# Expert phase: new homes for the staging and combine buffers, and a two-step return of the scattered expert rows with reworked ordering and row sums

A Trainium2 kernel in Tile, reviewed for correctness before it was run.

## The reference

~~~python
import math
import jax, jax.numpy as jnp
from jax import lax
import numpy as np
D_MODEL = 1024
BATCH = 1
SEQ = 512
DEPTH = 1
HEAD_DIM = 64
RWKV_WIDTH = D_MODEL // 2
MOBA_WIDTH = D_MODEL - RWKV_WIDTH
RWKV_HEADS = RWKV_WIDTH // HEAD_DIM
MOBA_HEADS = MOBA_WIDTH // HEAD_DIM
DECAY_RANK = 32
AAA_RANK = 32
GATE_RANK = 96
GN_EPS = 64e-5
L2_EPS = 1e-12
MOBA_BLOCK = 256
MOBA_TOPK = 3
Q_CHUNK = 128
N_GROUPS = 4
EXPERTS_PER_GROUP = 8
D_EXPERT = 256
EXPERT_TOPK = 2
LN_EPS = 1e-5
DEEPNORM_ALPHA = float((2 * DEPTH) ** 0.25)
DEEPNORM_BETA = float((8 * DEPTH) ** -0.25)
NEG_INF = -1e30
RWKV_SPLITS = (RWKV_WIDTH, RWKV_WIDTH, RWKV_WIDTH, DECAY_RANK, AAA_RANK, GATE_RANK)
MOBA_SPLITS = (MOBA_WIDTH, MOBA_WIDTH, MOBA_WIDTH)
RWKV_COLS = sum(RWKV_SPLITS)
IN_COLS = RWKV_COLS + sum(MOBA_SPLITS)
kernel_name = "rwkv7_moba_hier_moe_deepnorm"
def _split(p, sizes):
    idx = [int(i) for i in np.cumsum(sizes)[:-1]]
    return jnp.split(p, idx, axis=-1)
def _layer_norm(x, g, b):
    xf = x.astype(jnp.float32)
    mu = jnp.mean(xf, axis=-1, keepdims=True)
    var = jnp.mean(jnp.square(xf - mu), axis=-1, keepdims=True)
    y = (xf - mu) * lax.rsqrt(var + LN_EPS) * g.astype(jnp.float32) + b.astype(jnp.float32)
    return y.astype(x.dtype)
def _rwkv7_group(p_r, p_k, p_v, p_wd, p_ad, p_gd, w0, w_lora_up, a0, a_lora_up,
                 g_lora_up, k_k, k_a, r_k, gn_w, gn_b):
    f32 = jnp.float32
    B, T, C = p_r.shape
    H, N = RWKV_HEADS, HEAD_DIM
    r, k, v = p_r.astype(f32), p_k.astype(f32), p_v.astype(f32)
    w_log = -jax.nn.softplus(-(w0.astype(f32) + jnp.tanh(p_wd.astype(f32)) @ w_lora_up.astype(f32))) - 0.5
    decay = jnp.exp(-jnp.exp(w_log))
    a = jax.nn.sigmoid(a0.astype(f32) + p_ad.astype(f32) @ a_lora_up.astype(f32))
    g = jax.nn.sigmoid(p_gd.astype(f32)) @ g_lora_up.astype(f32)
    kk = (k * k_k.astype(f32)).reshape(B, T, H, N)
    kk = kk / jnp.maximum(jnp.linalg.norm(kk, axis=-1, keepdims=True), L2_EPS)
    k = k * (1.0 + (a - 1.0) * k_a.astype(f32))
    hd = lambda t: t.reshape(B, T, H, N)
    r_h, w_h, k_h, v_h, a_h = hd(r), hd(decay), hd(k), hd(v), hd(a)
    seq = tuple(t.transpose(1, 0, 2, 3) for t in (r_h, w_h, k_h, v_h, -kk, kk * a_h))
    def step(S, inp):
        rt, wt, kt, vt, at, bt = inp
        sa = jnp.einsum('bhij,bhj->bhi', S, at)
        S = S * wt[:, :, None, :] + sa[..., None] * bt[:, :, None, :] + vt[..., None] * kt[:, :, None, :]
        yt = jnp.einsum('bhij,bhj->bhi', S, rt)
        return S, yt
    S0 = jnp.zeros((B, H, N, N), f32)
    _, y = lax.scan(step, S0, seq)
    y = y.transpose(1, 0, 2, 3)
    mu = jnp.mean(y, axis=-1, keepdims=True)
    var = jnp.mean(jnp.square(y - mu), axis=-1, keepdims=True)
    y = ((y - mu) * lax.rsqrt(var + GN_EPS)).reshape(B, T, C) * gn_w.astype(f32) + gn_b.astype(f32)
    bonus = jnp.sum(r_h * k_h * r_k.astype(f32), axis=-1, keepdims=True) * v_h
    y = (y + bonus.reshape(B, T, C)) * g
    return y.astype(p_r.dtype)
def _moba_group(p_q, p_k, p_v):
    f32 = jnp.float32
    B, T, _ = p_q.shape
    H, Dh, L = MOBA_HEADS, HEAD_DIM, MOBA_BLOCK
    NB = T // L
    NC = T // Q_CHUNK
    K_EFF = min(MOBA_TOPK, NB)
    scale = 1.0 / math.sqrt(Dh)
    q = p_q.reshape(B, T, H, Dh).transpose(0, 2, 1, 3)
    Kb = p_k.reshape(B, T, H, Dh).transpose(0, 2, 1, 3).reshape(B, H, NB, L, Dh)
    Vb = p_v.reshape(B, T, H, Dh).transpose(0, 2, 1, 3).reshape(B, H, NB, L, Dh)
    kmean = jnp.mean(Kb.astype(f32), axis=3)
    slopes = 2.0 ** (-8.0 * (jnp.arange(H, dtype=f32) + 1.0) / H)
    gather = jax.vmap(jax.vmap(lambda kb, i: kb[i]))
    def chunk(c):
        start = c * Q_CHUNK
        q_c = lax.dynamic_slice_in_dim(q, start, Q_CHUNK, axis=2)
        t_pos = start + jnp.arange(Q_CHUNK)
        blk = start // L
        gate = jnp.einsum('bhcd,bhnd->bhcn', q_c.astype(f32), kmean)
        gate = jnp.where(jnp.arange(NB) < blk, gate, NEG_INF)
        _, idx = lax.top_k(gate, K_EFF)
        valid = jnp.arange(K_EFF) < blk
        K_sel = gather(Kb, idx)
        V_sel = gather(Vb, idx)
        s_sel = jnp.einsum('bhcd,bhckld->bhckl', q_c, K_sel).astype(f32) * scale
        key_pos = idx[..., None] * L + jnp.arange(L)
        dist = (t_pos[None, None, :, None, None] - key_pos).astype(f32)
        s_sel = s_sel - slopes[None, :, None, None, None] * dist
        s_sel = jnp.where(valid[None, None, None, :, None], s_sel, NEG_INF)
        s_sel = s_sel.reshape(B, H, Q_CHUNK, K_EFF * L)
        K_own = lax.dynamic_index_in_dim(Kb, blk, axis=2, keepdims=False)
        V_own = lax.dynamic_index_in_dim(Vb, blk, axis=2, keepdims=False)
        own_pos = blk * L + jnp.arange(L)
        d_own = (t_pos[:, None] - own_pos[None, :]).astype(f32)
        s_own = jnp.einsum('bhcd,bhld->bhcl', q_c, K_own).astype(f32) * scale
        s_own = s_own - slopes[None, :, None, None] * d_own[None, None]
        s_own = jnp.where((d_own >= 0)[None, None], s_own, NEG_INF)
        p = jax.nn.softmax(jnp.concatenate([s_sel, s_own], axis=-1), axis=-1)
        p_sel = p[..., :K_EFF * L].reshape(B, H, Q_CHUNK, K_EFF, L).astype(V_sel.dtype)
        p_own = p[..., K_EFF * L:].astype(V_own.dtype)
        out = (jnp.einsum('bhckl,bhckld->bhcd', p_sel, V_sel)
               + jnp.einsum('bhcl,bhld->bhcd', p_own, V_own))
        return out
    out = lax.map(chunk, jnp.arange(NC))
    out = out.transpose(1, 0, 3, 2, 4).reshape(B, T, H * Dh)
    return out
def _hier_moe(h, w_group, b_group, w_expert, b_expert, w1_exp, w3_exp, w2_exp):
    f32 = jnp.float32
    B, T, D = h.shape
    tok = h.reshape(B * T, D)
    g_logits = (tok @ w_group).astype(f32) + b_group.astype(f32)
    g_prob = jax.nn.softmax(g_logits, axis=-1)
    p_g, g_idx = lax.top_k(g_prob, 1)
    g_onehot = jax.nn.one_hot(g_idx[:, 0], N_GROUPS, dtype=f32)
    e_logits = ((tok @ w_expert).astype(f32) + b_expert.astype(f32)).reshape(-1, N_GROUPS, EXPERTS_PER_GROUP)
    e_in_group = jnp.einsum('ng,nge->ne', g_onehot, e_logits)
    e_prob = jax.nn.softmax(e_in_group, axis=-1)
    e_val, e_idx = lax.top_k(e_prob, EXPERT_TOPK)
    e_w = e_val / jnp.sum(e_val, axis=-1, keepdims=True) * p_g
    within = jnp.sum(jax.nn.one_hot(e_idx, EXPERTS_PER_GROUP, dtype=f32) * e_w[..., None], axis=1)
    gates = g_onehot[:, :, None] * within[:, None, :]
    gates = gates.astype(tok.dtype)
    out = jnp.zeros_like(tok)
    for gi in range(N_GROUPS):
        hid = jax.nn.silu(jnp.einsum('nd,edf->nef', tok, w1_exp[gi])) * jnp.einsum('nd,edf->nef', tok, w3_exp[gi])
        out = out + jnp.einsum('nef,efd->nd', hid * gates[:, gi, :, None], w2_exp[gi])
    return out.reshape(B, T, D)
def setup_inputs(seed: int = 0) -> dict:
    key = jax.random.key(seed)
    ks = jax.random.split(key, 32)
    f32 = jnp.float32
    D = D_MODEL
    nrm = lambda k, shape, s: jax.random.normal(k, shape, f32) * s
    return {
        "x": nrm(ks[0], (BATCH, SEQ, D), 1.0),
        "w_in": nrm(ks[1], (D, IN_COLS), D ** -0.5),
        "mu_shift": jax.random.uniform(ks[2], (RWKV_COLS,), f32),
        "w0": nrm(ks[3], (RWKV_WIDTH,), 0.5),
        "w_lora_up": nrm(ks[4], (DECAY_RANK, RWKV_WIDTH), 0.1 * DECAY_RANK ** -0.5),
        "a0": nrm(ks[5], (RWKV_WIDTH,), 0.1),
        "a_lora_up": nrm(ks[6], (AAA_RANK, RWKV_WIDTH), 0.1 * AAA_RANK ** -0.5),
        "g_lora_up": nrm(ks[7], (GATE_RANK, RWKV_WIDTH), GATE_RANK ** -0.5),
        "k_k": 0.85 + nrm(ks[8], (RWKV_WIDTH,), 0.05),
        "k_a": 1.0 + nrm(ks[9], (RWKV_WIDTH,), 0.05),
        "r_k": nrm(ks[10], (RWKV_HEADS, HEAD_DIM), 0.1),
        "gn_w": 1.0 + nrm(ks[11], (RWKV_WIDTH,), 0.01),
        "gn_b": nrm(ks[12], (RWKV_WIDTH,), 0.01),
        "w_out": nrm(ks[13], (D, D), DEEPNORM_BETA * D ** -0.5),
        "ln1_g": 1.0 + nrm(ks[14], (D,), 0.01),
        "ln1_b": nrm(ks[15], (D,), 0.01),
        "w_group": nrm(ks[16], (D, N_GROUPS), D ** -0.5),
        "b_group": nrm(ks[17], (N_GROUPS,), 0.01),
        "w_expert": nrm(ks[18], (D, N_GROUPS * EXPERTS_PER_GROUP), D ** -0.5),
        "b_expert": nrm(ks[19], (N_GROUPS * EXPERTS_PER_GROUP,), 0.01),
        "w1_exp": nrm(ks[20], (N_GROUPS, EXPERTS_PER_GROUP, D, D_EXPERT), D ** -0.5),
        "w3_exp": nrm(ks[21], (N_GROUPS, EXPERTS_PER_GROUP, D, D_EXPERT), D ** -0.5),
        "w2_exp": nrm(ks[22], (N_GROUPS, EXPERTS_PER_GROUP, D_EXPERT, D), DEEPNORM_BETA * D_EXPERT ** -0.5),
        "ln2_g": 1.0 + nrm(ks[23], (D,), 0.01),
        "ln2_b": nrm(ks[24], (D,), 0.01),
    }
def reference(x, w_in, mu_shift, w0, w_lora_up, a0, a_lora_up, g_lora_up, k_k, k_a, r_k,
              gn_w, gn_b, w_out, ln1_g, ln1_b, w_group, b_group, w_expert, b_expert,
              w1_exp, w3_exp, w2_exp, ln2_g, ln2_b):
    h = x
    for _ in range(DEPTH):
        p = h @ w_in
        p_rwkv, p_moba = p[..., :RWKV_COLS], p[..., RWKV_COLS:]
        p_prev = jnp.pad(p_rwkv[:, :-1], ((0, 0), (1, 0), (0, 0)))
        p_rwkv = p_rwkv + (p_prev - p_rwkv) * mu_shift
        p_r, p_k, p_v, p_wd, p_ad, p_gd = _split(p_rwkv, RWKV_SPLITS)
        y_a = _rwkv7_group(p_r, p_k, p_v, p_wd, p_ad, p_gd, w0, w_lora_up, a0, a_lora_up,
                           g_lora_up, k_k, k_a, r_k, gn_w, gn_b)
        q_m, k_m, v_m = _split(p_moba, MOBA_SPLITS)
        y_b = _moba_group(q_m, k_m, v_m)
        mix = jnp.concatenate([y_a, y_b.astype(y_a.dtype)], axis=-1) @ w_out
        h = _layer_norm(DEEPNORM_ALPHA * h + mix, ln1_g, ln1_b)
        ffn = _hier_moe(h, w_group, b_group, w_expert, b_expert, w1_exp, w3_exp, w2_exp)
        h = _layer_norm(DEEPNORM_ALPHA * h + ffn, ln2_g, ln2_b)
    return h
_drawn_inputs = setup_inputs
def setup_inputs(seed=0):
    import zlib
    import numpy as np
    out = dict(_drawn_inputs(seed))
    spreads = {}
    factors = {'w_lora_up': 8.0,
     'a0': 3.434,
     'a_lora_up': 4.569,
     'k_k': 8.0,
     'k_a': 3.345,
     'gn_w': 8.0,
     'gn_b': 8.0,
     'ln1_g': 3.723,
     'ln1_b': 3.895,
     'b_group': 8.0,
     'b_expert': 6.824,
     'ln2_g': 5.815,
     'ln2_b': 5.697}
    for name, (base, spread) in spreads.items():
        noise = np.random.default_rng([zlib.crc32(name.encode()), seed]).standard_normal(out[name].shape)
        drawn = base * np.exp(spread * noise) if base else spread * noise
        out[name] = __import__('jax').numpy.asarray(drawn.astype(out[name].dtype))
    for name, factor in factors.items():
        out[name] = (out[name] * factor).astype(out[name].dtype)
    return out
~~~

## The kernel before

This version passed the check below.

Parts that the change does not touch are left out, as marked.

~~~python
from contextlib import ExitStack
import numpy as np
import concourse.bass as bass
import concourse.tile as tile
from concourse import mybir
from concourse._compat import with_exitstack
F32 = mybir.dt.float32
F32R = mybir.dt.float32r
BF = mybir.dt.bfloat16
I32 = mybir.dt.int32
AF = mybir.ActivationFunctionType
OP = mybir.AluOpType
AX = mybir.AxisListType
ALPHA = float(2.0 ** 0.25)
NEGC = float(np.exp(-0.5))
NE = 32
CAP = 64
BASE = 7416
XW = 2784
EARLY = [
    ("tri", 130), ("bdone", 128), ("i64", 64), ("m16d", 64), ("minc", 64),
    ("mstr", 128), ("m16", 128), ("m32", 128), ("d16", 16), ("bm16", 8), ("hsel", 4),
]
LATE = [("ident", 128), ("iota512", 512)]
MID = [("cen", 128), ("qs", 4), ("nsig", 8), ("tie", 8), ("idc", 8), ("iota64", 64), ("tris", 128)]
# ... lines 26 to 62 left out
PC = {n: i for i, n in enumerate(
    ["muG"] + [f"mu{q}{hp}" for hp in range(4) for q in "KRV"] + ["muA"]
    + [f"{q}{hp}" for q in ("kk", "ka", "rk", "a0", "gw", "gb") for hp in range(4)])}
NPC = len(PC)
# ... lines 67 to 114 left out
class InOrder:
    def __init__(self, engine, after):
        self.engine, self.after, self.last = engine, after, None
    def __getattr__(self, name):
# ... lines 119 to 142 left out
IOTA = sum(w for n, w in MID[:[n for n, _ in MID].index("iota64")])
U32 = mybir.dt.uint32
@with_exitstack
def layer(ctx: ExitStack, tc: tile.TileContext, xT, xt, wb, wad, pc, wla, al, gl, cst, cst2, cst3, abias, wout,
          lnp, lnt, wr, br, wex, out):
    nc = tc.nc
    PE, V, S, P, SP = nc.tensor, nc.vector, nc.scalar, nc.gpsimd, nc.sync
    pool = ctx.enter_context(tc.tile_pool(name="sb", bufs=1))
    pps = ctx.enter_context(tc.tile_pool(name="ps", bufs=1, space=bass.MemoryType.PSUM))
    pdr = ctx.enter_context(tc.tile_pool(name="dr", bufs=1, space=bass.MemoryType.DRAM))
    base = Arena(pool.tile([128, BASE], F32, name="base"), BASE)
    B = [pps.tile([128, 512], F32, name=f"bank{i}") for i in range(8)]
    hdram = pdr.tile([512, 1024], F32, name="hdram")
    ydram = pdr.tile([1024, 1024], F32, name="ydram")
    rot, serial = {}, {}
    def area(tag, dt=F32):
        n = {"a": 4096, "b": 2048, "x": XW}[tag[0]]
        k = serial[tag] = serial.get(tag, 0) + 1
        return Arena(pool.tile([128, n], dt, name=f"{tag}_{k}", tag=tag, bufs=1), n)
# ... lines 162 to 168 left out
    def after(ins, first, why):
        tc.add_manual_dep(ins.ins, first.ins.name, mybir.DependencyInfo(
            mybir.DependencyClass.NoSync, mybir.DependencyReason.DATA), reason=why)
    strict = [False]
    def inorder(ins):
        if last[1] is not None:
            after(ins, last[1], "order")
# ... lines 176 to 178 left out
        return ins
    def mm(o, l, r, start=True, stop=True):
        return inorder(PE.matmul(o, l, r, start=start, stop=stop, skip_group_check=True))
    def tp(o, i):
        return inorder(PE.transpose(o, i, late("ident")))
    def bc(ap, n):
        return ap[:, None, :].to_broadcast([128, n, ap.shape[1]])
    def rsqrt(out, y, x, t, alone=False):
        V.tensor_scalar(t.bitcast(I32), x.bitcast(I32), 1, None, op0=OP.logical_shift_right)
        V.tensor_scalar(y.bitcast(I32), t.bitcast(I32), -1.0, float(0x5F3759DF), op0=OP.mult, op1=OP.add)
# ... lines 189 to 201 left out
    CE, CL, CM = (sum(w for _, w in q) for q in (EARLY, LATE, MID))
    HB = T(4096)
    Cl = T(CL)
    IDX, IDY, GT, NX, SUM, LNT = T(32), T(16), T(16), T(8), T(8), T(16)
# ... lines 206 to 211 left out
    A = {i: area(f"a{i}", F32R if i in (0, 1) else F32) for i in range(7)}
    BB = {i: area(f"b{i}", F32R if i < 2 else F32) for i in range(7)}
    XA = area("x")
# ... lines 215 to 259 left out
    PB = (0, 1)
    LB = (2, 3)
# ... lines 262 to 317 left out
    CH = [(T(128), T(128)) for _ in range(2)]
    vt = T(2048, BB[6])
    slots = [(T(1536, A[4]), T(1024, A[4]), T(512, A[4])), (T(1536, BB[4]), T(1024, A[4]), T(512, BB[4]))]
    PRI = {"ga2": 200, "ga1": -50}
# ... lines 322 to 405 left out
    QK = {}
    VF = T(512, XA)
# ... lines 408 to 452 left out
    def pre(hp, W, RB):
        d = st[hp]
        AR, BK = v3(d["AR"].f, 8), v3(d["BK"].f, 8)
        BD = [T(1024, *W) for _ in range(2)]
# ... lines 457 to 521 left out
        for g in range(2):
            cs = slice(4 * g, 4 * g + 4)
            Z, X, Y, WB = T(512, *W), T(512, *W), T(512, *W), T(1024, *W)
# ... lines 525 to 567 left out
    def chain(hp, cb):
        d = st[hp]
        qg, oh = v3(d["AR"].f, 8), v3(d["BK"].f, 8)
        Y = yo[hp]
        ST, SB_ = CH[hp % 2]
# ... lines 573 to 589 left out
    def gnorm(hp, GB):
        d = st[hp]
        Y = yo[hp]
# ... lines 593 to 615 left out
    RB = (4, 5, 6)
    CB_, GB = (7,), (7,)
    W = (A[6], BB[3], BB[5], H0, A[2])
# ... lines 619 to 626 left out
    FO, GO, PO, CO = 200, 0, 100, 0
# ... lines 628 to 642 left out
    HT = T(1024)
    A[2], A[4], A[6] = (area(f"a{j}", F32R) for j in (2, 4, 6))
    BB[3], BB[5] = area("b3", F32R), area("b5", F32R)
    SC = [[T(512, A[3]) for _ in range(2)] for _ in range(2)]
    PT = [T(512, A[3]) for _ in range(2)]
    DT = T(512, A[3])
    SP.dma_start(DT.f, abias)
    YB = [[(T(128, A[6]), T(128, A[6])) for _ in range(3)] for _ in range(4)]
    WO = [(T(1024, A[2], A[4]), T(1024, A[2], A[4])) for _ in range(4)]
# ... lines 652 to 654 left out
    def split_o(f):
        hi, lo = WO[f]
        S.activation(hi.f, RO[f % 3].f, AF.Copy)
        V.tensor_tensor(lo.f, RO[f % 3].f, hi.g, op=OP.subtract)
        if f + 3 < 8:
            load_o(f + 3)
    def oproj(ps, fs, yy, ns):
        for f in fs:
            y_h, y_l = yy(f)
            first, last = f == fs[0], f == fs[-1]
            mm(ps, y_h, WO[f][0].f[:, ns], start=first, stop=False)
            mm(ps, y_h, WO[f][1].f[:, ns], start=False, stop=False)
            mm(ps, y_l, WO[f][0].f[:, ns], start=False, stop=last)
    def opa(i):
        for n in range(2):
            ps = bank(OB)
            ns = slice(512 * n, 512 * n + 512)
            oproj(ps, range(4), lambda f: (yh[f].f[:, 128 * i:128 * i + 128], yl[f].f[:, 128 * i:128 * i + 128]), ns)
            V.scalar_tensor_tensor(hb[:, i, ns], hb[:, i, ns], ALPHA, ps, op0=OP.mult, op1=OP.add)
    def opb(i, fs, sums, ns_=range(2)):
        for n in ns_:
            ps = bank(OPB)
            ns = slice(512 * n, 512 * n + 512)
            oproj(ps, fs, lambda f: [t.f for t in YB[i][f - 4]], ns)
            V.scalar_tensor_tensor(hb[:, i, ns], hb[:, i, ns], 1.0, ps, op0=OP.mult, op1=OP.add,
                                   accum_out=SUM.f[:, 2 * i + n:2 * i + n + 1] if sums and i else None)
            if sums and i == 0:
                V.bn_stats(ST0.f[:, 6 * n:6 * n + 6], hb[:, 0, ns])
    OB, OPB, RKB = (0, 1, 5), (0, 5), 6
    RO = [T(1024, XA, BB[4]) for _ in range(3)]
# ... lines 685 to 696 left out
    for f in range(4):
        S.activation(yh[f].f, yo[f], AF.Copy)
        V.tensor_tensor(yl[f].f, yo[f], yh[f].g, op=OP.subtract)
    for i in range(3, -1, -1):
        SP.dma_start(hb[:, i, :], xt[:, 1024 * i:1024 * i + 1024])
    att(1)
    for i in range(3, -1, -1):
        opa(i)
    at()
    A[2], A[4] = area("a2", F32R), area("a4", F32R)
    WO += [(T(1024, A[j]), T(1024, A[k])) for j, k in ((2, 2), (2, 2), (4, 6), (4, 4))]
    for i in range(4):
        YB[i].append((T(128, A[4]), T(128, A[4])))
    split_some(range(4, 8))
    att(2)
# ... lines 712 to 714 left out
    SGL = T(36)
# ... lines 716 to 731 left out
    SA, SB = [0, 1, 5, 2, 6, 3, 4], [0, 1, 2, 3, 5, 4]
    wa_, wb_ = {}, {}
    HV = 4
    LQ = 15
    HP = 1
    def load_a(e, ids, eng=SP):
        if e < len(ids):
            wa_[e] = area(f"a{ids[e]}").t
            return eng.dma_start(wa_[e], wex[e, :, 0:4096])
        wa_[e] = wa_[e - len(ids)]
        return eng.dma_start(wa_[e], wex[e, :, 0:4096])
    def load_pair(e, n):
        for j in (e, e + 1):
            wa_[j] = wa_[j - n] if n else area(f"a{SA[j % len(SA)]}").t
        for q in range(0, 4096, 4096 // HV):
            for j in (e, e + 1):
                SP.dma_start(wa_[j][:, q:q + 4096 // HV], wex[j, :, q:q + 4096 // HV])
    def load_b(e, ids, eng=SP):
        wb_[e] = area(f"b{ids[e % len(ids)]}").t
        return eng.dma_start(wb_[e], wex[e, :, 4096:6144])
    load_b(0, SB)
    load_b(1, SB)
    load_b(2, SB)
    load_a(0, SA)
    load_b(3, SB)
    load_a(1, SA)
    load_b(4, SB)
    load_b(5, SB)
    LNP = T(2048, area("b6"))
    for j in range(2):
# ... lines 762 to 764 left out
    XA = area("x")
    SMs = [T(248, XA), T(248, XA), T(248, XA), T(248)]
    SHR = T(120, XA)
    RR, ST0, JK = T(304, XA), T(16, XA), T(1024, XA)
    OHt, OHP = [Part(JK, 256 * i, 256) for i in range(4)], [T(128, XA) for _ in range(4)]
    rrs = [RR.f[:, 76 * i:76 * i + 76] for i in range(4)]
    so = [0, 0]
# ... lines 772 to 775 left out
    def moments(i):
# ... lines 777 to 781 left out
        else:
            V.tensor_scalar(neg, SUM.f[:, 2 * i:2 * i + 1], SUM.f[:, 2 * i + 1:2 * i + 2], -1.0 / 1024, op0=OP.add, op1=OP.mult)
            S.activation(JK.b[:, 0:1024], hb[:, i, :], AF.Square, bias=neg, accum_out=var)
            V.tensor_scalar(x[:, 0:1], var, 1024e-5, None, op0=OP.add)
        V.tensor_scalar(y[:, 0:1].bitcast(I32), x[:, 0:1].bitcast(I32), -0.5, float(0x5F3759DF), op0=OP.mult, op1=OP.add)
# ... lines 787 to 799 left out
    rdram = pdr.tile([128, 304], F32, name="rdram")
    def slots_of(i, rr, buf, iota):
        oh_ = buf.b
        ins = V.tensor_tensor(v3(oh_, 8), iota[:, None, :].to_broadcast([128, 8, 64]),
                              rr[:, 0:8, None].to_broadcast([128, 8, 64]), op=OP.is_equal)
        if placed[0] is not None:
            after(ins, placed[0], "order")
        for q in range(4):
            for j in range(2):
                ins = mm(tab[:, 4 * q:4 * q + 4], oh_[:, 128 * q:128 * q + 128], v3(rr.bitcast(BF)[:, 16:24], 4)[:, :, j],
                         start=(i == 3 and q == 0 and j == 0), stop=(i == 0 and j == 1))
        return ins
    def gates_of(i, rr, buf, first):
        for q in range(4):
            after(mm(tab[:, 16 + 32 * q:48 + 32 * q], buf.b[:, 128 * q:128 * q + 128], rr.bitcast(BF)[:, 24 + 32 * q:56 + 32 * q],
                     start=False, stop=(i == 0)), first, "order")
    def read_rows():
        t = v3(tab[:, 0:16], 4)
        V.tensor_scalar(idi.rearrange("p (g q) -> p q g", g=4), t, 4096.0, None, op0=OP.add)
        V.tensor_scalar(idf.rearrange("p (g q) -> p q g", g=4), t, 4096.0, None, op0=OP.add)
    def read_gates(places=False):
        for e in range(2):
            q = slice(64 * e, 64 * e + 64)
            t = tab[q, 16:144].rearrange("p (q g e j) -> p q g e j", q=4, g=4, e=2)
            V.tensor_reduce(GT.f[q].rearrange("p (g q) -> p q g", g=4), t[:, :, :, e, 0:3], axis=AX.X, op=OP.add)
            if places:
                V.scalar_tensor_tensor(IDY.i[q].rearrange("p (g q) -> p q g", g=4), idf[q].rearrange("p (g q) -> p q g", g=4), 2.0,
                                       t[:, :, :, e, 3], op0=OP.mult, op1=OP.add)
    def turned(i, n):
        pt = B[TB[i][n]]
        for k in range(4):
            tp(v3(pt, 4)[:, k, :], hb[:, i, 512 * n + 128 * k:512 * n + 128 * k + 128])
        S.activation(HT.f[:, 512 * n:512 * n + 512], pt, AF.Copy)
    def logits(i, lg):
        pl = B[7]
# ... lines 835 to 840 left out
    def norm1(i, neg, y):
        h = hb[:, i, :]
        nb = small(4)[:, 0:1]
        V.tensor_tensor(nb, neg, y, op=OP.mult)
        for n in range(2):
            ns = slice(512 * n, 512 * n + 512)
            if i == 0 and n == 1:
                V.tensor_scalar(h[:, ns], h[:, ns], neg, y, op0=OP.add, op1=OP.mult)
            else:
                S.activation(h[:, ns], h[:, ns], AF.Identity, bias=nb, scale=y)
        SP.dma_start(hdram[128 * i:128 * i + 128, :], h)
    def rows0(i):
        h = hb[:, i, :]
        for n in range(2):
            for k in range(4):
                mm(XB[n][:, 128 * k:128 * k + 128], h[:, 512 * n + 128 * k:512 * n + 128 * k + 128], OHP[i].f,
                   start=(i == 3 and k == 0), stop=(i == 0))
        if i == 0:
            for n in range(2):
                gained(n, XB[n], HT)
    def gained(n, ps, dst):
        for k in range(4):
            d, c = dst.f[:, 512 * n + 128 * k:512 * n + 128 * k + 128], 4 * n + k
            src, g, b = ps[:, 128 * k:128 * k + 128], LNT.f[:, c:c + 1], LNT.f[:, 8 + c:9 + c]
            if k % 2:
                V.tensor_scalar(d, src, g, b, op0=OP.mult, op1=OP.add)
            else:
                S.activation(d, src, AF.Identity, bias=b, scale=g)
    def gains1(i, engines, wait=True, halves=range(2)):
        h = hb[:, i, :]
        for n in halves:
            ns = slice(512 * n, 512 * n + 512)
            E = engines[n]
            ins = E.tensor_tensor(h[:, ns], h[:, ns], LNP.f[:, ns], op=OP.mult)
            if E is V and wait:
                after(ins, placed[0], "order")
            if E is P:
                after(ins, g1, "order")
            E.tensor_tensor(h[:, ns], h[:, ns], LNP.f[:, 1024 + 512 * n:1536 + 512 * n], op=OP.add)
    XB = (B[2], B[3])
    def route(i, lg):
        lg4, lg32 = lg[:, 0:4], v3(lg[:, 4:36], 4)
        mx, ix, gg, r1 = (v3(t, 4) for t in (small(32), small(32), small(32), SHR.f[:, 8:40]))
        ix = ix.bitcast(U32)
        oo, ww8 = v4(small(64), 4, 2), v4(SHR.f[:, 40:104], 4, 2)
        og, e2, ex4, gm, gs = (small(4) for _ in range(5))
        ogt, gl_ = SHR.f[:, 104:108], SHR.f[:, 108:109]
        ww = v3(small(8), 4)
        gm, gs = gm[:, 0:1], gs[:, 0:1]
        rr = rrs[i]
        for g in range(4):
            V.max(mx[:, g, :], lg32[:, g, :])
        V.tensor_reduce(gm, lg4, axis=AX.X, op=OP.max)
        V.scalar_tensor_tensor(ogt, lg4, gm, tie[:, 0:4], op0=OP.is_equal, op1=OP.mult)
        for g in range(4):
            V.max_index(ix[:, g, :], mx[:, g, :], lg32[:, g, :])
        V.tensor_reduce(gl_, ogt, axis=AX.X, op=OP.max)
        V.tensor_scalar(og, ogt, gl_, None, op0=OP.is_equal)
        V.tensor_tensor(oo, late("iota512")[:, None, None, 0:8].to_broadcast([128, 4, 2, 8]),
# ... lines 900 to 904 left out
    def rank(i, lg4, mx, oo, gg, og, gm, ww, ww8, ex4, e2, gs, m4, r1, rr):
        prk = B[RKB][:, 0:32]
        for j in range(3, i, -1):
            mm(prk, onesb, mb[:, j, :], start=(j == 3), stop=False)
        mm(prk, trisb, mb[:, i, :], start=(i == 3))
        V.scalar_tensor_tensor(r1, v3(prk, 4), 1.0, m4, op0=OP.add, op1=OP.mult)
        V.tensor_reduce(rr[:, 0:8], r1.rearrange("p g e -> p e g"), axis=AX.X, op=OP.add)
        for e in range(2):
            ins = V.tensor_scalar(OHP[i].f[:, 64 * e:64 * e + 64], late("iota64"), rr[:, e:e + 1], og[:, 0:1],
                                  op0=OP.is_equal, op1=OP.mult)
        placed[0] = ins
        return lg4, mx, oo, gg, og, gm, ww, ww8, ex4, e2, gs
    placed = [None]
    def gates(i, lg4, mx, oo, gg, og, gm, ww, ww8, ex4, e2, gs, part=None):
        E = P if i else V
        rb = rrs[i].bitcast(BF)
        late_ = lambda x: after(x, placed[0], "order")
        if part != 1:
            late_(V.tensor_tensor(v3(rb[:, 16:24], 4), og[:, :, None].to_broadcast([128, 4, 2]),
                                  cc("idc")[:, None, 2 * i:2 * i + 2].to_broadcast([128, 4, 2]), op=OP.mult))
        if part == 0:
            return
        late_(V.tensor_scalar(ex4, lg4, gm, None, op0=OP.subtract))
        S.activation(ex4, ex4, AF.Exp, accum_out=gs)
        late_(V.tensor_tensor(e2, mx[:, :, 1], mx[:, :, 0], op=OP.subtract))
        S.activation(e2, e2, AF.Exp)
        V.reciprocal(gs, gs)
        V.tensor_scalar(ww[:, :, 0], e2, 1.0, None, op0=OP.add)
        V.reciprocal(ww[:, :, 0], ww[:, :, 0])
        V.scalar_tensor_tensor(ww[:, :, 0], ww[:, :, 0], gs, og, op0=OP.mult, op1=OP.mult)
        V.tensor_tensor(ww[:, :, 1], ww[:, :, 0], e2, op=OP.mult)
        V.tensor_tensor(ww8, oo, ww[:, :, :, None].to_broadcast([128, 4, 2, 8]), op=OP.mult)
        V.tensor_tensor(gg, ww8[:, :, 0, :], ww8[:, :, 1, :], op=OP.add)
        g4 = gg.rearrange("p g (q e) -> p q g e", q=4)
        rt = rb[:, 24:152].rearrange("p (q g e j) -> p q g e j", q=4, g=4, e=2)
        E.tensor_tensor(rt[:, :, :, :, 3], oo[:, :, 1, :].rearrange("p g (q e) -> p q g e", q=4),
                        og[:, None, :, None].to_broadcast([128, 4, 4, 2]), op=OP.mult)
        for j in range(3):
            E.tensor_copy(rt[:, :, :, :, j], g4)
            if j < 2:
                E.tensor_tensor(g4, g4, rt[:, :, :, :, j], op=OP.subtract)
    kept, ny = {}, {}
    TB = {3: (1, 1), 2: (1, 1), 1: (1, 1), 0: (1, 6)}
    def routing(i):
        opb(i, range(7, 8), True)
        for n in range(2):
            turned(i, n)
        picks(i)
        ranks(i)
    def picks(i):
        so[:] = [0, i]
# ... lines 956 to 965 left out
    def late_loads(es):
        for e in es:
            load_a(e, SA)
    cnt = B[6]
    def count():
        for j in range(4):
            mm(cnt[:, 0:32], onesb, mb[:, j, :], start=(j == 0), stop=(j == 3))
    MODE = (
        "a3 a2 a1 a0 w0 Q3 P3 Q2 P2 l2 l5 U3 V3 S3 X3 L3 U2 R3 Q1 P1 e3 o3 V2 S2 X2 L2 R2 Q0 P0 l3 "
        "l4 e2 o2 U1 V1 S1 X1 L1 R1 U0 V0 S0 X0 L0 R0 c0 l6 g3 g2 o1 o0"
    )
    acts = {"a": lambda i: attn(i, 3), "p": lambda i: opb(i, range(4, 7), False), "r": routing, "o": rows0, "e": entries,
            "w": lambda i: router(), "W": lambda i: opb(i, range(7, 8), True), "L": picks, "R": ranks,
            "T": lambda i: [turned(i, n) for n in range(2)],
            "U": lambda i: opb(i, range(7, 8), True, [0]), "V": lambda i: opb(i, range(7, 8), True, [1]), "Q": lambda i: opb(i, range(4, 7), False, [0]), "P": lambda i: opb(i, range(4, 7), False, [1]),
            "S": lambda i: turned(i, 0), "X": lambda i: turned(i, 1), "c": lambda i: count(), "l": lambda i: late_loads([i]), "g": lambda i: gains1(i, (P, V), False, (1,))}
    for w in MODE.split():
        acts[w[0]](int(w[1]))
    for i in (1, 0):
        gates(i, *kept[i], part=0)
        ins = slots_of(i, rrs[i], OHt[i], late("iota64"))
    read_rows()
    for t in (SMs[3], WR, BR, SGL, Mb, CBt, Cm, PCt, OM, HA, *smls):
        t.free()
    hd, hdT = T(256), T(256)
    GA = [T(1024)]
    P.memset(GA[0].f, 0.0)
    def gather(p):
        return P.indirect_dma_start(out=GA[(p - 1) % 2].f, out_offset=None, in_=hdram,
                             in_offset=bass.IndirectOffsetOnAxis(ap=idi[:, p:p + 1], axis=0),
                             bounds_check=511, oob_is_err=False)
    def ups(p, ht, ph):
        for k in range(8):
            for e in range(2):
                ins = mm(ph[64 * e:64 * e + 64, :], v3(ht.f, 8)[:, k, 64 * e:64 * e + 64],
                   wa_[2 * p + e][:, 512 * k:512 * k + 512], start=(k == 0), stop=(k == 7))
        return ins
    g1 = gather(1)
    for i in (1, 0):
        gates(i, *kept[i], part=1)
    strict[0], last[1] = True, ins
    ins = ups(0, HT, B[0])
    strict[0], last[1] = False, None
    for i in range(3, -1, -1):
        gates_of(i, rrs[i], OHt[i], ins)
    read_gates(True)
    mc, over = SHR.f[:, 0:1], SHR.f[:, 8:15]
    V.tensor_reduce(mc, cnt[:, 0:32], axis=AX.X, op=OP.max)
    V.tensor_scalar(over, late("iota512")[:, CAP:512:CAP], mc, None, op0=OP.is_lt)
    V.tensor_reduce(mc, over, axis=AX.X, op=OP.add)
    V.tensor_copy(NX.i[:, 0:1], mc)
    XA = area("x")
    YY = [T(1024, XA) for _ in range(2)]
    YH, YL, OT = [], [], []
    HTs = [HT]
    def combining():
        X2 = area("x", F32R)
        YH[:], YL[:], OT[:] = [T(512, X2) for _ in range(2)], [T(512, X2) for _ in range(2)], [T(512, X2)]
    def rows(p, halves=range(2), dst=None):
        for n in halves:
            pt = bank((1, 2))
            for k in range(4):
                tp(v3(pt, 4)[:, k, :], GA[(p - 1) % 2].f[:, 512 * n + 128 * k:512 * n + 128 * k + 128])
            gained(n, pt, dst or HT)
    def combine(p, units=range(8), sums=False):
        end = p == 15
        order = LO if end else [(i, n) for n in range(2) for i in range(4)]
        for u in units:
            i, n = order[u]
            ns = slice(512 * n, 512 * n + 512)
            pc_ = B[(6, 7, 1, 2, 0, 4, 5, 3)[u]] if end else B[(6, 7, 1, 6, 7, 2, 6, 7)[4 * n + i]]
            ot = (OT_ if end else OT)[0].f[:, 128 * i:128 * i + 128]
            mm(pc_, ot, YH[n].f, stop=False)
            mm(pc_, ot, YL[n].f, start=False)
            if end:
                LP[i, n] = pc_
            else:
                V.scalar_tensor_tensor(hb[:, i, ns], hb[:, i, ns], 1.0, pc_, op0=OP.mult, op1=OP.add,
                                       accum_out=SUM.f[:, 2 * i + n:2 * i + n + 1] if p == 14 else None)
    def hidden(p, ph):
        S.activation(hd.f, ph[:, 0:256], AF.Silu)
        V.scalar_tensor_tensor(hd.f, ph[:, 256:512], GT.f[:, p:p + 1], hd.f, op0=OP.mult, op1=OP.mult)
    def turn(pt):
        for f in range(2):
            tp(pt[:, 128 * f:128 * f + 128], hd.f[:, 128 * f:128 * f + 128])
        S.activation(hdT.f, pt[:, 0:256], AF.Copy)
    def down(p, n, py):
        for f in range(2):
            for e in range(2):
                mm(py[64 * e:64 * e + 64, :], hdT.f[:, 128 * f + 64 * e:128 * f + 64 * e + 64],
                   wb_[2 * p + e][:, 1024 * n + 512 * f:1024 * n + 512 * f + 512],
                   start=(f == 0), stop=(f == 1))
    def parts(n, py):
        S.activation(YH[n].f, py, AF.Copy)
        V.tensor_tensor(YL[n].f, py, YH[n].g, op=OP.subtract)
    def ot(p):
        V.tensor_scalar(OT[0].f, late("iota512"), idf[:, p:p + 1], None, op0=OP.is_equal)
    CBE = ((0, 1), (2, 3), (4, 5), (6, 7), ())
    CBS = ((0, 1), (2, 3, 4), (), (5, 6, 7))
    def last_pair(sb, first_down):
        p = 15
        cbs = lambda k: combine(p - 1, CBE[k])
        strict[0], last[1] = True, last[0]
        last_buffers()
        V.tensor_scalar(OT_[0].f, late("iota512"), idf[:, p:p + 1], None, op0=OP.is_equal)
        cbs(4)
        for e in range(2):
            row_sums(e, 0)
        ups(p, HTs[p % len(HTs)], B[0])
        hidden(p, B[0])
        row_sums(0, 1)
        cbs(0)
        turn(B[3])
        row_sums(1, 1)
        cbs(1)
        py = bank((4, 5))
        down(p, 0, py)
        parts(0, py)
        cbs(2)
        sums(B[3])
        cbs(3)
        means(B[3])
        combine(15, range(PRE))
        py = bank((4, 5))
        down(p, 1, py)
        parts(1, py)
        combine(15, range(PRE, 8))
        strict[0], last[1] = False, None
        last_norm()
    def loads_b(p):
        if p == 12:
            for e in (30, 31):
                wb_[e] = area(f"b{SB[e % 6]}").t
            for n in range(2):
                for e in (30, 31):
                    SP.dma_start(wb_[e][:, 1024 * n:1024 * n + 1024], wex[e, :, 4096 + 1024 * n:5120 + 1024 * n])
        for e in range(2 * p + 6, min(2 * p + 8, NE - 2)):
            load_b(e, SB)
    def experts_first():
        for i in range(4):
            gains1(i, (P, V), True, (0,) if f"g{i}" in MODE else range(2))
        after(SP.dma_start(rdram, RR.f), g1, "rows first")
        BB[6] = area("b6")
        GA.append(T(1024, BB[6]))
        HTs.append(T(1024, BB[6]))
        P.memset(GA[1].f, 0.0)
        gather(2)
        strict[0], last[1] = True, last[0]
        def second(p):
            Y = YY[p % 2]
            for n in range(2):
                py = B[4 + n]
                down(p, n, py)
                if n:
                    V.tensor_copy(Y.g[:, 512:1024], py)
                else:
                    S.activation(Y.g[:, 0:512], py, AF.Copy)
            P.indirect_dma_start(out=ydram, out_offset=bass.IndirectOffsetOnAxis(ap=IDY.i[:, p:p + 1], axis=0),
                                 in_=Y.g, in_offset=None, bounds_check=1023, oob_is_err=False)
            loads_b(p)
        for p in range(15):
            ph = B[6] if p % 2 and p < LATE_ else B[0]
            if p:
                ups(p, HTs[p % 2], ph)
            if p == 13:
                L2.append(area(f"a{SA[4]}"))
                G2 = T(2048, L2[0])
                for j in range(2):
                    SP.dma_start(G2.f[:, 1024 * j:1024 * j + 1024], lnp[2 + j:3 + j, :].to_broadcast([128, 1024]))
                P.tensor_scalar(G2.f[:, 0:1024], G2.f[:, 0:1024], -12.0 * K_ ** 5, None, op0=OP.mult)
                L2.append(G2)
            late_a = []
            if p < HP:
                load_pair(2 * p + 7, 7)
            for e in range(2 * p + 7, min(2 * p + 9, 2 * LQ) if p >= HP else 0):
                if p < 4 or e == 2 * p + 7:
                    load_a(e, SA)
                else:
                    late_a.append(e)
            hidden(p, ph)
            if p < LATE_:
                rows(p + 1, dst=HTs[(p + 1) % 2])
                if p + 3 < 16:
                    gather(p + 3)
# ... lines 1150 to 1154 left out
            else:
# ... lines 1156 to 1166 left out
                cbs(2)
                rows(p + 1, (0,), HTs[(p + 1) % 2])
                cbs(3)
                rows(p + 1, (1,), HTs[(p + 1) % 2])
                if p + 3 < 16:
                    gather(p + 3)
                ot(p)
                py = bank((4, 5))
                down(p, 1, py)
                parts(1, py)
            for e in late_a:
                load_a(e, SA)
        gained_rows()
        last_pair(SB, None)
    RT = []
    def back():
        for j in range(2):
            t = T(4096, area(f"a{SA[5 + j]}"))
            for q in range(2):
                RT.append(Part(t, 2048 * q, 2048))
        for i in range(4):
            P.dma_start(RT[i].f, ydram.rearrange("(t r) d -> t (r d)", r=2)[128 * i:128 * i + 128, :])
    def gained_rows():
        for i in range(4):
            for r in range(2):
                for n in range(2):
                    E = P if n and r == 0 else V
                    h = hb[:, i, 512 * n:512 * n + 512]
                    E.tensor_tensor(h, h, RT[i].f[:, 1024 * r + 512 * n:1024 * r + 512 * n + 512], op=OP.add)
    def experts_more(sa, sb):
        na, nb = len(sa), len(sb)
        for e in range(max(na, nb)):
            if e < na:
                load_a(e, sa)
            if e < nb:
                load_b(e, sb)
        gather(0)
        gather(1)
        rows(0)
        gather(2)
        for p in range(15):
            cbs = lambda k: combine(p - 1, CBS[k]) if p > 0 else None
            strict[0], last[1] = False, None
            ups(p, HT, B[0])
            for e in range(2 * p + na, min(2 * p + na + 2, NE)):
                load_a(e, sa)
            hidden(p, B[0])
            strict[0], last[1] = True, last[0]
            cbs(0)
            turn(B[3])
# ... lines 1217 to 1226 left out
            ot(p)
            strict[0], last[1] = False, None
            py = bank((4, 5))
            down(p, 1, py)
            parts(1, py)
            for e in range(2 * p + nb, min(2 * p + nb + 2, NE)):
                load_b(e, sb)
        HTs[:] = [HT]
        last_pair(sb, None)
    def last_buffers():
        L34[:] = area(f"a{SA[0]}"), area(f"a{SA[1]}", F32R)
        SMs[:] = [T(160, L2[0])]
        so[:] = [0, 0]
        L34.append([small(4), small(4), small(4), small(8)] + [small(4) for _ in range(5)] + [small(8)])
        L34.append(T(512, L2[0]).f)
        OT_[0] = T(512, L34[1])
        L34.append(v3(T(4096, L34[0]).f, 4))
    def row_sums(e, n):
        rs = L34[2][9]
        if n == 0:
            V.tensor_reduce(rs[:, 2 * e:2 * e + 2], v3(wb_[30 + e][:, 0:1024], 2), axis=AX.X, op=OP.add)
            return
        for f in range(2):
            c = 1024 * n + 512 * f
            S.activation(L34[3], wb_[30 + e][:, c:c + 512], AF.Copy, accum_out=rs[:, 4 + 2 * e + f:5 + 2 * e + f])
    def sums(pt):
        rs, ys = L34[2][9], L34[2][0]
        V.tensor_tensor(rs[:, 0:4], rs[:, 0:4], rs[:, 4:8], op=OP.add)
        for f in range(2):
            for e in range(2):
                mm(pt[64 * e:64 * e + 64, 256:257], hdT.f[:, 128 * f + 64 * e:128 * f + 64 * e + 64], rs[:, 2 * e + f:2 * e + f + 1],
                   start=(f == 0), stop=(f == 1))
        S.activation(ys[:, 0:1], pt[:, 256:257], AF.Copy)
    def means(pt):
        ys, neg0, neg = L34[2][0:3]
        for i in range(4):
            mm(pt[:, 260 + i:261 + i], OT_[0].g[:, 128 * i:128 * i + 128], ys[:, 0:1])
        S0 = v3(SUM.f, 4)
        V.tensor_tensor(neg0, S0[:, :, 0], S0[:, :, 1], op=OP.add)
        V.tensor_tensor(neg0, neg0, pt[:, 260:264], op=OP.add)
        V.tensor_scalar(neg, neg0, -1.0 / 1024, None, op0=OP.mult)
    def last_norm():
        ys, neg0, neg, q, x, y, s, u = L34[2][:8]
        junk, o = L34[3:5]
        g, b = L2[1].f[:, 0:1024], L2[1].f[:, 1024:2048]
        EN = {k: InOrder(e, after) for k, e in zip("VSP", (V, S, P))}
        OV, OS, OP_ = (EN[k] for k in "VSP")
        h = lambda t, i, n: t[:, i, 512 * n:512 * n + 512]
        gn = lambda t, n: t[:, 512 * n:512 * n + 512]
        def centre(i, n, e):
            OV.scalar_tensor_tensor(h(hb, i, n), LP[i, n], neg[:, i:i + 1], h(hb, i, n), op0=OP.add, op1=OP.add)
        def square(i, n, e):
            c = q[:, 2 * i + n:2 * i + n + 1]
            if e == "S":
                OS.activation(junk, h(hb, i, n), AF.Square, accum_out=c)
            else:
                OV.scalar_tensor_tensor(h(o, i, n), h(hb, i, n), 1.0, h(hb, i, n), op0=OP.mult, op1=OP.mult, accum_out=c)
        def root(i, n, e):
            E = OV
            r = slice(i, n + 1)
            x_, y_, s_, u_ = (t[:, r] for t in (x, y, s, u))
            q2 = v3(q[:, 2 * i:2 * n + 2], n + 1 - i)
# ... lines 1289 to 1300 left out
        def gain(i, n, e):
            EN[e].tensor_tensor(h(o, i, n), h(hb, i, n), gn(g, n), op=OP.mult)
        def scale(i, n, e):
            OS.activation(h(o, i, n), h(o, i, n), AF.Copy, scale=y[:, i:i + 1])
        def store(i, n, E):
            E.dma_start(out[128 * i:128 * i + 128, 512 * n:512 * n + 512], h(o, i, n))
# ... lines 1307 to 1315 left out
    LP = {}
    K_ = 0.703952253
    OT_ = [None]
    LO = [(int(w[0]), int(w[1])) for w in "00 10 20 30 01 11 21 31".split()]
    PRE = 2
    LATE_ = 13
    TAIL = (
# ... lines 1323 to 1325 left out
    )
    L2, L34 = [], []
    experts_first()
    placed[0] = None
    _, (nv,) = nc.values_load_multi_w_load_instructions(NX.i[0:1, 0:1], min_val=0, max_val=7)
    with tc.For_i(0, nv, 1):
        L6 = area(f"b{SB[0]}")
        RQ, OHB, IO = T(304, L6), T(256, L6), T(64, L6)
        SP.dma_start(RQ.f, rdram)
        SP.dma_start(IO.f, cst3[:, IOTA:IOTA + 64])
        rq = v3(RQ.f, 4)
        V.tensor_scalar(rq[:, :, 0:8], rq[:, :, 0:8], -float(CAP), None, op0=OP.add)
        SP.dma_start(rdram, RQ.f)
        for i in range(3, -1, -1):
            ins = slots_of(i, rq[:, i, :], OHB, IO.f)
            gates_of(i, rq[:, i, :], OHB, ins)
        read_rows()
        read_gates()
        experts_more(SA[2:4] + SA[5:], SB)
def prep(i):
    a = lambda n: np.asarray(i[n])
    x = a("x")[0]
    w = a("w_in")
    blk = lambda c: w[:, c].reshape(8, 128, -1).transpose(1, 0, 2).reshape(128, -1)
    ar = np.arange
    cols = [np.concatenate([ar(1600, 1696), ar(1536, 1568)])]
    for hp in range(4):
        cols += [ar(512 + 128 * hp, 640 + 128 * hp), ar(128 * hp, 128 * hp + 128), ar(1024 + 128 * hp, 1152 + 128 * hp)]
    for m in range(4):
        cols += [ar(128 * m + c, 128 * m + c + 128) for c in (1696, 2208, 2720)]
    mu = a("mu_shift")
# ... lines 1357 to 1363 left out
    pc[:, PC["muA"]] = np.tile(mu[1568:1600], 4)
    for hp in range(4):
        s = slice(128 * hp, 128 * hp + 128)
        for j, q in enumerate("KRV"):
            pc[:, PC[f"mu{q}{hp}"]] = mu[cols[1 + 3 * hp + j]]
# ... lines 1369 to 1372 left out
    d["al"] = np.tile(a("a_lora_up"), (4, 1))
# ... lines 1374 to 1387 left out
def kernel(**inputs):
    import concourse.bacc as _bacc
    from concourse.bass_utils import run_bass_kernel_spmd as _run
    nc = _bacc.Bacc("TRN2", target_bir_lowering=False, num_devices=1)
    arrays, args = {}, []
    for name, v in prep(inputs).items():
        arrays[f"in_{name}"] = v
        args.append(nc.dram_tensor(f"in_{name}", v.shape, mybir.dt.from_np(v.dtype), kind="ExternalInput").ap())
    args.append(nc.dram_tensor("out_0", (512, 1024), F32, kind="ExternalOutput").ap())
# ... lines 1397 to 1401 left out
~~~

## The change

The change lets the second gather buffer start earlier by placing it and the second transposed-row buffer in the `x` area. The scatter staging `YY` moves to `b6`, and the combine operands move to area `a4`. The rows returned from `ydram` now pass through a single 4096-wide area in two rounds, first the even rows and then the odd ones. GpSimd does the right half of each row and VectorE the left half, and the last left-half addition also produces the row sums for the final norm. Order edges keep the gains behind the gate work and the additions behind more urgent VectorE work; the first row sums move to ScalarE, and the overflow loop drops to three weight areas.

~~~diff
--- before.py
+++ after.py
@@ -862,21 +862,19 @@
         for k in range(4):
             d, c = dst.f[:, 512 * n + 128 * k:512 * n + 128 * k + 128], 4 * n + k
             src, g, b = ps[:, 128 * k:128 * k + 128], LNT.f[:, c:c + 1], LNT.f[:, 8 + c:9 + c]
             if k % 2:
-                V.tensor_scalar(d, src, g, b, op0=OP.mult, op1=OP.add)
+                gained_[0] = V.tensor_scalar(d, src, g, b, op0=OP.mult, op1=OP.add)
             else:
                 S.activation(d, src, AF.Identity, bias=b, scale=g)
     def gains1(i, engines, wait=True, halves=range(2)):
         h = hb[:, i, :]
         for n in halves:
             ns = slice(512 * n, 512 * n + 512)
             E = engines[n]
             ins = E.tensor_tensor(h[:, ns], h[:, ns], LNP.f[:, ns], op=OP.mult)
-            if E is V and wait:
-                after(ins, placed[0], "order")
-            if E is P:
-                after(ins, g1, "order")
+            if wait:
+                after(ins, gated[E is V], "order")
             E.tensor_tensor(h[:, ns], h[:, ns], LNP.f[:, 1024 + 512 * n:1536 + 512 * n], op=OP.add)
     XB = (B[2], B[3])
     def route(i, lg):
         lg4, lg32 = lg[:, 0:4], v3(lg[:, 4:36], 4)
@@ -913,9 +911,9 @@
             ins = V.tensor_scalar(OHP[i].f[:, 64 * e:64 * e + 64], late("iota64"), rr[:, e:e + 1], og[:, 0:1],
                                   op0=OP.is_equal, op1=OP.mult)
         placed[0] = ins
         return lg4, mx, oo, gg, og, gm, ww, ww8, ex4, e2, gs
-    placed = [None]
+    placed, gated, gained_ = [None], {}, [None]
     def gates(i, lg4, mx, oo, gg, og, gm, ww, ww8, ex4, e2, gs, part=None):
         E = P if i else V
         rb = rrs[i].bitcast(BF)
         late_ = lambda x: after(x, placed[0], "order")
@@ -939,9 +937,9 @@
         rt = rb[:, 24:152].rearrange("p (q g e j) -> p q g e j", q=4, g=4, e=2)
         E.tensor_tensor(rt[:, :, :, :, 3], oo[:, :, 1, :].rearrange("p g (q e) -> p q g e", q=4),
                         og[:, None, :, None].to_broadcast([128, 4, 4, 2]), op=OP.mult)
         for j in range(3):
-            E.tensor_copy(rt[:, :, :, :, j], g4)
+            gated[E is V] = E.tensor_copy(rt[:, :, :, :, j], g4)
             if j < 2:
                 E.tensor_tensor(g4, g4, rt[:, :, :, :, j], op=OP.subtract)
     kept, ny = {}, {}
     TB = {3: (1, 1), 2: (1, 1), 1: (1, 1), 0: (1, 6)}
@@ -1014,13 +1012,12 @@
     V.tensor_scalar(over, late("iota512")[:, CAP:512:CAP], mc, None, op0=OP.is_lt)
     V.tensor_reduce(mc, over, axis=AX.X, op=OP.add)
     V.tensor_copy(NX.i[:, 0:1], mc)
     XA = area("x")
-    YY = [T(1024, XA) for _ in range(2)]
-    YH, YL, OT = [], [], []
+    YY, YH, YL, OT = [], [], [], []
     HTs = [HT]
     def combining():
-        X2 = area("x", F32R)
+        X2 = area(f"a{SA[6]}", F32R)
         YH[:], YL[:], OT[:] = [T(512, X2) for _ in range(2)], [T(512, X2) for _ in range(2)], [T(512, X2)]
     def rows(p, halves=range(2), dst=None):
         for n in halves:
             pt = bank((1, 2))
@@ -1040,12 +1037,13 @@
             if end:
                 LP[i, n] = pc_
             else:
                 V.scalar_tensor_tensor(hb[:, i, ns], hb[:, i, ns], 1.0, pc_, op0=OP.mult, op1=OP.add,
-                                       accum_out=SUM.f[:, 2 * i + n:2 * i + n + 1] if p == 14 else None)
+                                       accum_out=SUM.f[:, 2 * i + n:2 * i + n + 1] if p == 14 and (n or not first[0]) else None)
+    first = [True]
     def hidden(p, ph):
         S.activation(hd.f, ph[:, 0:256], AF.Silu)
-        V.scalar_tensor_tensor(hd.f, ph[:, 256:512], GT.f[:, p:p + 1], hd.f, op0=OP.mult, op1=OP.mult)
+        return V.scalar_tensor_tensor(hd.f, ph[:, 256:512], GT.f[:, p:p + 1], hd.f, op0=OP.mult, op1=OP.mult)
     def turn(pt):
         for f in range(2):
             tp(pt[:, 128 * f:128 * f + 128], hd.f[:, 128 * f:128 * f + 128])
         S.activation(hdT.f, pt[:, 0:256], AF.Copy)
@@ -1071,9 +1069,9 @@
         cbs(4)
         for e in range(2):
             row_sums(e, 0)
         ups(p, HTs[p % len(HTs)], B[0])
-        hidden(p, B[0])
+        done = hidden(p, B[0])
         row_sums(0, 1)
         cbs(0)
         turn(B[3])
         row_sums(1, 1)
@@ -1083,8 +1081,10 @@
         parts(0, py)
         cbs(2)
         sums(B[3])
         cbs(3)
+        if first[0]:
+            returned(0, done, True)
         means(B[3])
         combine(15, range(PRE))
         py = bank((4, 5))
         down(p, 1, py)
@@ -1104,11 +1104,12 @@
     def experts_first():
         for i in range(4):
             gains1(i, (P, V), True, (0,) if f"g{i}" in MODE else range(2))
         after(SP.dma_start(rdram, RR.f), g1, "rows first")
+        GA.append(T(1024, XA))
+        HTs.append(T(1024, XA))
         BB[6] = area("b6")
-        GA.append(T(1024, BB[6]))
-        HTs.append(T(1024, BB[6]))
+        YY[:] = [T(1024, BB[6]) for _ in range(2)]
         P.memset(GA[1].f, 0.0)
         gather(2)
         strict[0], last[1] = True, last[0]
         def second(p):
@@ -1175,25 +1176,33 @@
                 down(p, 1, py)
                 parts(1, py)
             for e in late_a:
                 load_a(e, SA)
-        gained_rows()
+        returned(0, gained_[0])
+        returned(1)
+        for i in range(4):
+            P.dma_start(RT[i].f, ydram.rearrange("(t r) d -> r t d", r=2)[1, 128 * i:128 * i + 128, :])
+        returned(1)
         last_pair(SB, None)
+        first[0] = False
     RT = []
     def back():
-        for j in range(2):
-            t = T(4096, area(f"a{SA[5 + j]}"))
-            for q in range(2):
-                RT.append(Part(t, 2048 * q, 2048))
+        t = T(4096, area(f"a{SA[5]}"))
+        yr = ydram.rearrange("(t r) d -> r t d", r=2)
         for i in range(4):
-            P.dma_start(RT[i].f, ydram.rearrange("(t r) d -> t (r d)", r=2)[128 * i:128 * i + 128, :])
-    def gained_rows():
+            RT.append(Part(t, 1024 * i, 1024))
+            P.dma_start(RT[i].f, yr[0, 128 * i:128 * i + 128, :])
+    def returned(n, ins=None, sums=False):
         for i in range(4):
-            for r in range(2):
-                for n in range(2):
-                    E = P if n and r == 0 else V
-                    h = hb[:, i, 512 * n:512 * n + 512]
-                    E.tensor_tensor(h, h, RT[i].f[:, 1024 * r + 512 * n:1024 * r + 512 * n + 512], op=OP.add)
+            ns = slice(512 * n, 512 * n + 512)
+            h, r = hb[:, i, ns], RT[i].f[:, ns]
+            if n:
+                P.tensor_tensor(h, h, r, op=OP.add)
+            elif sums:
+                after(V.scalar_tensor_tensor(h, h, 1.0, r, op0=OP.mult, op1=OP.add,
+                                             accum_out=SUM.f[:, 2 * i:2 * i + 1]), ins, "order")
+            else:
+                after(V.tensor_tensor(h, h, r, op=OP.add), ins, "order")
     def experts_more(sa, sb):
         na, nb = len(sa), len(sb)
         for e in range(max(na, nb)):
             if e < na:
@@ -1242,14 +1251,11 @@
         OT_[0] = T(512, L34[1])
         L34.append(v3(T(4096, L34[0]).f, 4))
     def row_sums(e, n):
         rs = L34[2][9]
-        if n == 0:
-            V.tensor_reduce(rs[:, 2 * e:2 * e + 2], v3(wb_[30 + e][:, 0:1024], 2), axis=AX.X, op=OP.add)
-            return
         for f in range(2):
             c = 1024 * n + 512 * f
-            S.activation(L34[3], wb_[30 + e][:, c:c + 512], AF.Copy, accum_out=rs[:, 4 + 2 * e + f:5 + 2 * e + f])
+            S.activation(L34[3], wb_[30 + e][:, c:c + 512], AF.Copy, accum_out=rs[:, 4 * n + 2 * e + f:4 * n + 2 * e + f + 1])
     def sums(pt):
         rs, ys = L34[2][9], L34[2][0]
         V.tensor_tensor(rs[:, 0:4], rs[:, 0:4], rs[:, 4:8], op=OP.add)
         for f in range(2):
@@ -1340,9 +1346,9 @@
             ins = slots_of(i, rq[:, i, :], OHB, IO.f)
             gates_of(i, rq[:, i, :], OHB, ins)
         read_rows()
         read_gates()
-        experts_more(SA[2:4] + SA[5:], SB)
+        experts_more(SA[2:4] + SA[5:6], SB)
 def prep(i):
     a = lambda n: np.asarray(i[n])
     x = a("x")[0]
     w = a("w_in")
~~~

## The check

The check is the build for the chip, then a run in the instruction-level simulator with its race detector on. The run must end, and the outputs must be finite and agree with the reference within bounds. The ways it can end:

A. it passes
B. a data race: two accesses to the same memory (SBUF, PSUM or DRAM) that nothing orders, a PSUM bank conflict among them
C. a semaphore race: a wait that different increments can meet, or an increment or clear that is not ordered with a wait and can change what the wait sees
D. deadlock or hang: instructions wait on each other for ever, whether the build finds the cycle, the simulator stops, or the run times out
E. NaN or inf turns up in an output or on the way
F. wrong values: finite, but they differ from the reference by more than the check allows
G. a read of memory that was never written or still holds another tile's data, or an access out of bounds
H. the build refuses the kernel: no space, an operand or instruction that the hardware rules do not allow, or a check of the builder such as low-precision accumulation
I. the chip stops the program with an error

## The review, before the run

**Area `x`.** The third `XA` now holds `GA[1]` and `HTs[1]`, 2048 of 2784 columns. Its first write is `P.memset(GA[1].f, 0.0)`.
- Its last traced access is `SP.dma_start(rdram, RR.f)`, which precedes the memset.
- `gates_of`, `read_gates` and the `NX` copy also come earlier, and none of them waits on `GA[1]`. There is no slot cycle.
- The overflow loop still uses `GA[1]`. `combining()` no longer asks for a new `x` tile, so the buffer survives.

**Area `b6`.** `YY` takes 2 × 1024 = 2048 columns, exactly full. Its first write is in `second(0)`. The earlier tenant `LNP` is last read in `gains1`, traced before it. Those gains depend on gate work and not on `YY`.

**Area `a4`, the least trusted place.** `X2` needs 5 × 512 = 2560 of 4096 columns.
- With `SA = [0,1,5,2,6,3,4]` and reuse every 7, `a4` holds experts 6, 13, 20 and 27. Expert 27 is last read by `ups(13)`.
- The call to `combining()` is in lines not shown. The first write to `X2` is `parts` or `ot` of p = 13, after `ups(13)` in the code, because p ≤ 12 goes through `second`.
- An early `tile()` call would be harmless, since the slot is taken at first write. The third `x` tile is likewise requested before `RR` is last read.
- Inside the loop `SA[2:4] + SA[5:6]` is `[5, 2, 3]`, so `a4` is not reallocated under `YH`, `YL` and `OT`.

**Three weight areas in the loop.** Experts 0–2 load first. Trip p then loads 2p+3 and 2p+4 into the buffers that `ups(p)` just read, up to 31 at p = 14. Pair p+1 needs 2p+2 and 2p+3, both already requested. Every expert is loaded once, and Tile orders each reload after the reads.

**`RT` in `a3`.** Four parts of 1024 fill 4096. `a3` last held expert 26, read by `ups(13)`. The unseen call to `back()` already needed `a3` and `a4` free, so it likely comes after that.
- The first load takes even rows of `ydram`. The reload takes odd rows and overwrites `RT` after both halves were read, by VectorE in `returned(0, gained_[0])` and GpSimd in `returned(1)`. Tile tracks that write-after-read across engines.
- The view `"(t r) d -> r t d"` indexed `[1, 128*i:...]` has shape [128, 1024] and matches the destination.

**Is every contribution added once?** Even-left, even-right and odd-right are added before `last_pair`. Odd-left is added by `returned(0, done, True)`. That makes four of four, and `first[0]` keeps the loop from repeating the last one.

**Row sums.**
- In the first pass, `combine(14)` accumulates only for n = 1, and odd-right is already in `hb` then.
- `SUM[2i]` comes from `returned(0, done, True)`, after units 0–3 of `combine(14)` and before `means`.
- In the loop `first[0]` is False, so both halves accumulate as before.
- `row_sums` column `4n + 2e + f` gives 0–3 and 4–7, the layout `sums` expects.

**Order edges.**
- `gated[False]` is set by `gates(1)` on GpSimd and `gated[True]` by `gates(0)` on VectorE, both before `experts_first`.
- The MODE calls `g3` and `g2` pass `wait=False`, so no missing key is read.
- `gained_[0]` and `done` are VectorE instructions traced before their dependents. Neither edge is added inside the loop, so none crosses the loop boundary.
- Dropping the `g1` edge on the gains costs no correctness. The gather reads `hdram`, and the store from `hb` to `hdram` is ordered against the in-place gain by tile tracking.

**Engine rules.** GpSimd touches only SBUF in `returned(1)`, which matters because the Trainium skill's PSUM page rules out any GpSimd access to PSUM. The VectorE form with `accum_out` is the one `combine` already uses.

**Uninitialised reads.** `GA[1]` is still zeroed before the gather, which may skip out-of-range rows. `YH`, `YL`, `OT` and `HTs[1]` are written in full before being read.

**Numerics.** Only the order of fp32 additions changes.

Chances: A 88, B 2, C 1, D 3, E 1, F 2, G 2, H 1, I 0.
Forecast: A.

## The result

The version passed the check. It also gave the right result on a Trainium2 chip.

## Which parts matter

Each of these was run through the same check:

- the change without its part at lines 1018 to 1047 (from `YY = [T(1024, XA) for _ in range(2)]`) of the kernel before: was refused by the build ("MemoryError: 1024 words: free [[(2048, 736)]] /   line 1334, in layer: experts_first() /   line 1108, in experts_first: GA.append(T(1024, XA))")

## Why

The change moves buffers between fixed arenas, so it stands or falls on column counts and on who last reads each area.

**Area `x`: the one part the evidence tests.** The area holds `XW = 2784` columns. `GA[1]` and `HTs[1]` take 1024 each, 2048 in all. They fit only because `YY` left for `b6`.

The run without the part at lines 1018 to 1047 shows this. `YY` stays in `x`, 736 words are free, and the build refuses at `GA.append(T(1024, XA))` with "1024 words: free [[(2048, 736)]]". That part also holds the `combining()` move, `first` and the return value of `hidden`, but the build stopped before any of those could matter. The run settles the space question and nothing more.

**Keeping `x` alive.** In the first pass `last_pair` reads `HTs[p % len(HTs)]` with p = 15, which is `HTs[1]`, and the overflow loop gathers into `GA[1]` again. Had `combining()` kept `area("x", F32R)`, the new tile's first write (`parts` or `ot`) would stand in code before those later uses of `GA[1]` and `HTs[1]`. It would wait for a slot whose holder is still read further on, by `ups(15)`, which the strict TensorE order puts behind the `combine` matmuls that read `YH`: a slot cycle (not run). The move to `area(f"a{SA[6]}", F32R)` avoids it.

**Area `a4`.** It holds experts 6, 13, 20 and 27. `ups(13)` reads the last, in code before the first write to `YH`, `YL` or `OT`. In the loop, `SA[2:4] + SA[5:6]` is areas 5, 2 and 3. With the old `SA[5:]` the loop would request `a4` at its first loads, ahead of the loop's own use of `YH`, `YL` and `OT`: the same kind of cycle (not run). Three areas suffice, because trip p reloads 2p+3 and 2p+4 into the buffers `ups(p)` has just read, ending with 31 at p = 14.

**`RT` in two rounds.** Four parts of 1024 fill `a3`, whose expert 26 was also last read by `ups(13)`. The second round, the odd rows of `ydram`, overwrites `RT` only after `returned(0, gained_[0])` and the first `returned(1)`, both traced earlier. Tile's write-after-read tracking holds the DMA back.

The odd left halves are added once, in `returned(0, done, True)`. `if first[0]:` keeps the loop from repeating them, at a time when `a3` again holds weights. Without that guard the loop would read `RT` after `a3` had been requested for weights, the same kind of cycle (not run).

**Row sums.** `combine(14)` units 0 to 3 are the left halves. Their sums would lack the odd rows, so the accumulator is off for n = 0 in the first pass. `returned(0, done, True)` writes `SUM[2i]` instead, after `cbs(3)` and before `means`. For n = 1 both `returned(1)` calls already stand before `last_pair`. Leaving the old `accum_out` condition would only have added an earlier write, replaced by the later one. Dropping the `accum_out` in `returned` would have left `means` without this pass's left sums (not run).

**Order edges.** `after` makes a NoSync edge, so it orders issue and does not wait for completion. Each pair that the change adds sits on one engine: `gated[E is V]` matches the engine of the gain, and `gained_[0]` and `done` are VectorE instructions. The data hazards are covered by Tile's own tracking.

**Not settled.** No run isolates the `RT` rounds, the sums, the edges or the three-area loop. Nothing shown says whether `nv` was above zero, so the loop body may not have executed in the check. The lines holding the calls to `back()` and `combining()` are left out.

## On a chip

The Trainium skill's GPSIMD page says consecutive Pool instructions are no barrier between Q7 cores. In `returned(1)` each addition reads and writes the same partitions of `hb` and `RT`, so by the code every core stays within its own partitions. The chip gave the right result here, but nothing shown says how often it was run or whether the overflow loop was entered.

## The review in hindsight

The forecast was right. The deciding work was counting each area and finding its last reader: "2048 of 2784 columns" for `x`, "exactly full" for `b6`, expert 27 "last read by `ups(13)`" for `a4`, and `[5, 2, 3]` for the loop's areas. The run with a part left out fails at the very allocation the first count covers, with 736 words free because `YY` still sat in `x`.

The review also closed the accounting of the returned rows, "four of four", and tied the left sums to `returned(0, done, True)`. Its reasoning on where `back()` and `combining()` are called rests on left-out lines and was marked as such. It did not ask whether the overflow loop runs at all in the check.

## What to carry to other kernels

When buffers trade places among fixed arenas, add up each arena's columns after the move. The left-out run shows one such move refused when the buffer that had to leave stayed behind. For every area that gets a new tile, find the last read or write of the old one in code order, including uses inside a later loop. When an accumulation is split into rounds, check that each contribution is added once and that the sum is taken after the last one.
